# A change to a kernel

A Trainium2 kernel in Tile. Each change is traced through the code before it is run; then its result is given, and at the end why.

## The inputs

From the reference program:

~~~python
D_MODEL = 1024
BATCH = 1
SEQ = 256
DEPTH = 2
CHUNK = 64
Q_BLOCK = 128
EPS = 1e-6
NEG = -1e30
FOX_HEADS = 4
FOX_DIM = 64
DIFF_HEADS = 4
DIFF_QK = 64
DIFF_V = 2 * DIFF_QK
MLA_HEADS = 4
MLA_NOPE = 64
MLA_ROPE = 32
MLA_V = 64
MLA_Q_RANK = 256
MLA_KV_RANK = 128
ROPE_THETA = 10000.0
D_FF = 2816
CONV_W = 3
MIX_WIDTH = FOX_HEADS * FOX_DIM + DIFF_HEADS * DIFF_V + MLA_HEADS * MLA_V
IN_SIZES = (FOX_HEADS * FOX_DIM, FOX_HEADS * FOX_DIM, FOX_HEADS * FOX_DIM, FOX_HEADS,
            DIFF_HEADS * 2 * DIFF_QK, DIFF_HEADS * 2 * DIFF_QK, DIFF_HEADS * DIFF_V,
            MLA_Q_RANK, MLA_KV_RANK, MLA_ROPE)
IN_COLS = sum(IN_SIZES)
RET_HEAD_DIM = 128
RET_WIDTH = D_MODEL // 2
RET_HEADS = RET_WIDTH // RET_HEAD_DIM
HGRN_HEAD_DIM = 128
HGRN_WIDTH = D_MODEL - RET_WIDTH
HGRN_HEADS = HGRN_WIDTH // HGRN_HEAD_DIM
MIX_WIDTH_2 = RET_WIDTH + HGRN_WIDTH
IN_WIDTHS = [RET_WIDTH] * 4 + [HGRN_WIDTH] * 5
IN_COLS_2 = sum(IN_WIDTHS)
RET_CHUNK = 128
HGRN_CHUNK = 64
def setup_inputs(seed=0):
    out = dict(first_inputs(seed))
    for name, value in second_inputs(seed + 1).items():
        if name != "x":
            out[name + "_2"] = value
    return out
def setup_inputs(seed=0):
    import zlib
    import numpy as np
    out = dict(_drawn_inputs(seed))
    spreads = {}
    factors = {'q_norm_g': 8.0,
     'kv_norm_g': 6.026,
     'ret_norm_g_2': 3.542,
     'hgrn_norm_g_2': 3.692,
     'lower_bounds_2': 5.873,
     'norm2_g_2': 2.732,
     'final_norm_g_2': 2.824}
    for name, (base, spread) in spreads.items():
        noise = np.random.default_rng([zlib.crc32(name.encode()), seed]).standard_normal(out[name].shape)
        drawn = base * np.exp(spread * noise) if base else spread * noise
        out[name] = __import__('jax').numpy.asarray(drawn.astype(out[name].dtype))
    for name, factor in factors.items():
        out[name] = (out[name] * factor).astype(out[name].dtype)
    return out
~~~

## The kernel

This version passes the check below. Parts that the changes do not touch are left out, as marked.

~~~python
import math
from contextlib import ExitStack
import numpy as np
import concourse.bass as bass
import concourse.tile as tile
from concourse import mybir
from concourse._compat import with_exitstack
F32 = mybir.dt.float32
F32R = mybir.dt.float32r
U8 = mybir.dt.uint8
AF = mybir.ActivationFunctionType
OP = mybir.AluOpType
AX = mybir.AxisListType
PSUM = bass.MemoryType.PSUM
T = 256
D = 1024
KD = D // 128
DFF = 2816
# ... lines 19 to 24 stand in the diff
def host_constants():
    f = np.float32
    c = {}
    p = np.arange(128)
    t = np.arange(T)
    c["ident"] = np.eye(128, dtype=f)
# ... lines 31 to 56 left out
    c["iota32"] = np.broadcast_to(np.arange(32, dtype=f), (128, 32))
    return {k: np.ascontiguousarray(v) for k, v in c.items()}
def halves(n=2):
    return [(slice(i * 128, i * 128 + 128)) for i in range(n)]
def interleave(dense, chain):
# ... lines 62 to 68 stand in the diff
        active = [g for g in active if next(g, StopIteration) is not StopIteration]
# ... lines 70 to 76 stand in the diff
    def __init__(self, ctx, tc, a):
        self.ctx, self.tc, self.nc, self.a = ctx, tc, tc.nc, a
        self.C = self.pool(ctx, "consts")
        self.S = self.pool(ctx, "small", 8)
        self.pa = self.pool(ctx, "pacc", 4, space=PSUM)
        self.pm = self.pool(ctx, "pmm", 4, space=PSUM)
        self.n = 0
    def pool(self, ctx, name, bufs=1, **kw):
        return ctx.enter_context(self.tc.tile_pool(name=name, bufs=bufs, reuse_waits="tile", **kw))
    def nm(self, s):
        self.n += 1
        return f"{s}_{self.n}"
    def til(self, P, shape, tag, bufs=1, dt=F32):
        return P.tile(shape, dt, tag=tag, name=self.nm(tag), bufs=bufs)
    def acc(self):
        return self.pa.tile([128, 512], F32, tag="acc", name=self.nm("acc"))
    def mm(self):
        return self.pm.tile([128, 512], F32, tag="mm", name=self.nm("mm"))
    def small(self, n, tag="sm"):
        return self.S.tile([128, n], F32, tag=f"{tag}{n}", name=self.nm("sm"))
    def col(self, r):
        return self.pc[:, r:r + 1]
    def ring(self, ctx, name, size, **kw):
        self.RAW, self.ring_size, self.ring_next = self.pool(ctx, name, **kw), size, 0
    def raw(self, src, kc, n):
        t = self.RAW.tile([128, kc, n], F32, tag=f"raw{self.ring_next % self.ring_size}", name=self.nm("raw"))
# ... lines 103 to 111 stand in the diff
            h, l = (self.W.tile([128, u, n], F32R, tag=f"w{(self.w_next + j) % self.w_size}", name=self.nm("w" + "hl"[j]))
                    for j in range(2))
            self.w_next += 2
            r = raw[:, i * u:i * u + u]
            nc.scalar.copy(h, r)
            nc.vector.tensor_sub(l, r, h.bitcast(F32))
            parts.append((h, l))
        return lambda k: (parts[k // u][0][:, k % u], parts[k // u][1][:, k % u])
    def split_x(self, h, l, src, scale=None):
        nc = self.nc
        if scale is None:
            nc.scalar.copy(h, src)
            nc.vector.tensor_sub(l, src, h.bitcast(F32))
        else:
            nc.scalar.activation(h, src, AF.Copy, scale=scale)
            nc.vector.scalar_tensor_tensor(l, src, scale, h.bitcast(F32), OP.mult, OP.subtract)
    def mm_T(self, out, w, ft, x, kc=8):
        nc = self.nc
        for k in range(kc):
            wh, wl = w(k)
            xh, xl = x(k)
# ... lines 133 to 136 left out
    def mm_tok(self, out, x, m, w, c0, n, start, stop):
        nc = self.nc
        (wh, wl), (xh, xl) = w, x
        a, b = xh[:, m * 128:m * 128 + 128], xl[:, m * 128:m * 128 + 128]
        nc.tensor.matmul(out, lhsT=a, rhs=wh[:, c0:c0 + n], start=start, stop=False)
        nc.tensor.matmul(out, lhsT=a, rhs=wl[:, c0:c0 + n], start=False, stop=False)
        nc.tensor.matmul(out, lhsT=b, rhs=wh[:, c0:c0 + n], start=False, stop=stop)
    def item_T(self, w_in, c0, X, done):
        def run(w):
            ps = self.acc()
# ... lines 147 to 155 stand in the diff
                    acc.extend(self.acc() for m in range(2))
                for k in range(4):
                    for m in range(2):
# ... lines 159 to 213 stand in the diff
        self.x = C.tile([128, 2, D], F32, name="x_res")
        for m in range(2):
            nc.sync.dma_start(self.x[:, m], a["x"][0, m * 128:m * 128 + 128, :])
        self.ident = C.tile([128, 128], F32, name="ident")
        nc.sync.dma_start(self.ident, a["ident"])
# ... lines 219 to 233 left out
    def const(self, P, name, shape, dt=F32):
# ... lines 235 to 237 left out
    def setup_a(self, P):
# ... lines 239 to 243 left out
        self.tri = self.const(P, "tri", [128, 2, T])
        self.fmask = self.const(P, "fmask", [128, 384])
# ... lines 246 to 249 left out
        fb = a["fgate_b"]
        self.fb = P.tile([128, 2, 4], F32, name="fgate_b")
        q.dma_start(self.fb, bass.AP(tensor=fb.tensor, offset=fb.offset, ap=[[0, 128], [4, 2], [1, 4]]))
        pr = P.tile([128, 2, 2, 64], F32, name="lam_pr")
# ... lines 254 to 270 left out
        ps = self.mm()
        for l in range(2):
            crow = self.X.tile([44, 4, 128], F32, tag="xs", name=self.nm("crow"))
# ... lines 274 to 279 left out
    def softmax(self, A, ps, bias, tag):
# ... lines 281 to 285 left out
        for m, (c, n) in enumerate(((0, 128), (128, 256))):
            nc.vector.tensor_tensor_reduce(ns[:, c:c + n], ps[:, c:c + n], bias[:, c:c + n], -1.0, BIG,
                                           OP.add, OP.min, accum_out=mx[:, m:m + 1])
            nc.scalar.activation(p[:, c:c + n], ns[:, c:c + n], AF.Exp, bias=mx[:, m:m + 1], scale=-1.0,
                                 accum_out=rs[:, m:m + 1])
        return p, rs
    def transpose_p(self, A, p):
        nc = self.nc
        ps = self.mm()
        for b in range(3):
            nc.tensor.transpose(ps[:, b * 128:b * 128 + 128], p[:, b * 128:b * 128 + 128], self.ident)
        pt = self.til(A, [128, 384], "pt", 3)
        nc.scalar.copy(pt, ps[:, :384])
        return pt
# ... lines 300 to 306 stand in the diff
        def pair(k0):
            if k0 not in o_pairs:
                o_pairs[k0] = (self.til(self.X, [128, 2, T], "oh", 3, F32R), self.til(self.X, [128, 2, T], "ol", 3, F32R))
            return o_pairs[k0]
        wq = tile_([128, 2, 384], "wq")
        nc.sync.dma_start(wq, a["w_uq"][i].rearrange("(k p) c -> p k c", p=128))
        wkv = tile_([128, 4, 2, 64], "wkv")
        nc.sync.dma_start(wkv, a["w_ukv"][i].rearrange("p (h a d) -> p h a d", h=4, a=2))
        cq, ckv = tile_([128, 2, 256], "cq"), tile_([128, 2, 128], "ckv")
# ... lines 316 to 319 left out
        vm, qs = tile_([128, 2, 256], "vm"), tile_([128, 2, 4, 96], "qs")
        def latent_in(acc):
# ... lines 322 to 324 left out
            ss = self.small(4, "ss")
            for m in range(2):
                nc.scalar.activation(cq[:, m], acc[m][:, 0:256], AF.Square, scale=1.0 / 16, accum_out=ss[:, m:m + 1])
                nc.scalar.activation(ckv[:, m], acc[m][:, 256:384], AF.Square, scale=128.0 ** -0.5,
                                     accum_out=ss[:, 2 + m:3 + m])
            ms = self.small(4)
# ... lines 331 to 336 left out
        def latent():
# ... lines 338 to 350 left out
            for m in range(2):
# ... lines 352 to 355 left out
                pv = ps[:, :384].rearrange("p (h d) -> p h d", h=4)
# ... lines 357 to 377 left out
        dq, dk = tile_([128, 4, T], "dq"), tile_([128, 4, T], "dk")
        dv = tile_([128, 2, 512], "dv")
        def to_sb(dst, scale):
            return lambda ps: nc.scalar.activation(dst.rearrange("p a b -> p (a b)"), ps, AF.Copy, scale=scale)
        def dv_in(acc):
            for m in range(2):
# ... lines 384 to 397 stand in the diff
                        nc.scalar.activation(dst[b, 2 * ft + j], ps[b, ft * T:ft * T + T], AF.Copy, scale=scale)
# ... lines 399 to 411 stand in the diff
                    for j in range(2):
                        base, b = 64 * (1 - j), s * 2 + pr
# ... lines 414 to 428 stand in the diff
            for h in hs:
                ps = self.mm()
                nc.tensor.matmul(ps[:, 0:128], lhsT=q(h)[:, 0:128], rhs=k(h)[:, 0:128], start=True, stop=True)
                nc.tensor.matmul(ps[:, 128:384], lhsT=q(h)[:, 128:256], rhs=k(h), start=True, stop=True)
                sm.append(self.softmax(A, ps, bias, "0"))
            yield
            pts = []
            for p, rs in sm:
                ri = self.small(2)
                nc.vector.reciprocal(ri, rs)
                for m, (c, n) in enumerate(QT):
                    nc.vector.tensor_scalar(p[:, c:c + n], p[:, c:c + n], ri[:, m:m + 1], None, OP.mult)
                pts.append(self.transpose_p(A, p))
            yield
            po = self.mm()
            for kb in range(2):
                for j, h in enumerate(hs):
                    nc.tensor.matmul(po[64 * j:64 * j + 64, kb * 128:T], lhsT=v(kb, h),
                                     rhs=pts[j][:, 2 * kb * 128:2 * kb * 128 + T - kb * 128],
                                     start=kb == 0, stop=kb == 1, tile_position=(0, 64 * j))
            oh, ol = pair(k0)
            self.split_x(oh[:, pr], ol[:, pr], po[:, :T])
        def attend_diff(h):
# ... lines 452 to 475 left out
            ss = self.small(2, "ss")
            od = tile_([128, 2, 128], "od", 2)
            for m in range(2):
                nc.scalar.activation(od[:, m], po[:, m * 128:m * 128 + 128], AF.Square, scale=128.0 ** -0.5,
                                     accum_out=ss[:, m:m + 1])
            nc.vector.tensor_copy(od.rearrange("p a b -> p (a b)"), po[:, :T])
            ms = self.small(2)
# ... lines 483 to 485 left out
            for m in range(2):
                nc.vector.tensor_scalar(od[:, m], od[:, m], r[:, m:m + 1], None, OP.mult)
            ps = self.mm()
            for m in range(2):
                nc.tensor.transpose(ps[:, m * 128:m * 128 + 128], od[:, m], self.ident)
            oh, ol = pair(2 + h // 2 * 2)
# ... lines 492 to 510 stand in the diff
            return self.split_w(w[k0 * 128:k0 * 128 + 256, :].rearrange("(k p) c -> p k c", p=128), 2, D)
        def item(j):
            last = j == len(order) - 2
            ks = order[j:] if last else order[j:j + 1]
            def run(ws):
# ... lines 516 to 522 stand in the diff
        prods = [((h[:, k], l[:, k]), w(k)) for (h, l), w in blocks for k in range(2)]
        if not last:
            for j, (x, w) in enumerate(prods):
                for m in range(2):
                    for n in range(2):
                        self.mm_tok(acc[m][n], x, m, w, n * 512, 512, first and j == 0, False)
# ... lines 529 to 535 left out
    def rope_a_apply(self, A, dst, src, which, m, nh):
        nc = self.nc
        tab = self.rope_a[:, which, m]
        bc = lambda c0, n: tab[:, None, c0:c0 + n].to_broadcast([128, nh, n])
        t = self.til(A, [128, nh, 32], f"rope{nh}", 2)
        nc.vector.tensor_tensor(t[:, :, 0:16], src[:, :, 16:32], bc(32, 16), OP.mult)
        nc.vector.tensor_tensor(t[:, :, 16:32], src[:, :, 0:16], bc(48, 16), OP.mult)
        nc.vector.tensor_tensor(dst, src, bc(0, 32), OP.mult)
        nc.vector.tensor_add(dst, dst, t)
# ... lines 545 to 558 stand in the diff
                y.append(self.til(A, [128, 2, T], f"y{s}", 2))
                for j in range(2):
                    ft = s * 22 + b * 2 + j
                    cw = lambda r: self.cv[:, i, r, ft:ft + 1]
                    pj, yj = ps[s][:, j * T:j * T + T], y[s][:, j]
                    nc.scalar.activation(yj, pj, AF.Identity, bias=cw(3), scale=cw(2))
# ... lines 565 to 573 left out
        def weights(b):
            return self.split_w(w_down[b * 256:b * 256 + 256, :].rearrange("(k p) c -> p k c", p=128), 2, D)
        H = {}
        for b in range(NB):
            H[b] = up(b)
            if b >= LAG:
                self.tok_block(acc, [(H.pop(b - LAG), weights(b - LAG))], b == LAG, False)
        for b in range(NB - LAG, NB - 2):
            self.tok_block(acc, [(H.pop(b), weights(b))], False, False)
        self.tok_block(acc, [(H[b], weights(b)) for b in (NB - 2, NB - 1)], False, True)
    def final_norm(self, P, g):
        nc = self.nc
# ... lines 586 to 592 stand in the diff
    def setup_b(self, P):
        nc = self.nc
        self.rope_b = self.const(P, "rope_b", [128, 2, T])
        self.perm = self.const(P, "perm", [128, 128])
        self.decay = self.const(P, "decay", [128, 4, 384])
        self.iota32 = self.const(P, "iota32", [128, 32])
# ... lines 599 to 617 left out
        self.lb = P.tile([128, 4], F32, name="lb")
        nc.vector.tensor_add(self.lb, e[:, 0], e[:, 1])
        nc.vector.tensor_sub(self.lb, self.lb, e[:, 0])
        self.omlb = P.tile([128, 4], F32, name="omlb")
        nc.vector.tensor_scalar(self.omlb, self.lb, -1.0, 1.0, OP.mult, OP.add)
# ... lines 623 to 629 stand in the diff
        o_pairs = {}
        def pair(k0):
            if k0 not in o_pairs:
# ... lines 633 to 639 stand in the diff
        def f_in(d, half):
# ... lines 641 to 651 stand in the diff
            return done
        def q_in(half):
            hs = slice(2 * half, 2 * half + 2)
            def done(ps):
                sg = tile_([128, 512], "sg", 2)
# ... lines 657 to 664 stand in the diff
            return bass.AP(tensor=zz.tensor, offset=zz.offset,
                           ap=[list(zz.ap[0]), [step + 4 * T, 2], [2 * step, n // (2 * step)], [1, step]])
        def recurrence():
            for m in range(2):
                ps = self.mm()
# ... lines 670 to 673 left out
            for j in range(7):
# ... lines 675 to 678 left out
                for m in range(2):
                    ps = self.mm()
                    for h in range(4):
                        nc.tensor.matmul(iv(ps[:, h * 128:h * 128 + 128]), lhsT=KC[:, h, TS[m]],
                                         rhs=zview(ZQ, h * T + m * 128, 128, h_), start=True, stop=True)
                    nc.vector.copy_predicated(AT[:, m, :, TS[m]],
# ... lines 685 to 701 stand in the diff
                for h in range(4):
                    nc.tensor.matmul(ps[:, h * 128:h * 128 + 128], lhsT=ZK[:, m, h, TS[m]],
                                     rhs=ZQ[:, 1 - m, h, TS[1 - m]], start=True, stop=True)
                nc.scalar.copy(AT[:, m, :, TS[1 - m]], ps.rearrange("p (h t) -> p h t", h=4))
        def recurrence_out():
            o.append(self.til(self.X, [128, 2, 512], "xs"))
            for m in range(2):
# ... lines 709 to 713 left out
                ss = self.small(1, "ss")
                nc.scalar.activation(o[0][:, m], ph, AF.Square, scale=512.0 ** -0.5, accum_out=ss)
                ms = self.small(1)
# ... lines 717 to 720 left out
        def recurrence_gate():
            for m in range(2):
                nc.vector.tensor_mul(o[0][:, m], o[0][:, m], val["hg"][:, m])
            yield
            for pr in range(2):
                ps = self.mm()
                oh, ol = pair(4 + 2 * pr)
                for j in range(2):
                    for m in range(2):
# ... lines 730 to 739 stand in the diff
                nc.tensor.matmul(sw, lhsT=self.perm, rhs=raw, start=True, stop=True)
                bc = lambda r: self.rope_b[:, None, r].to_broadcast([128, 2, T])
                tmp = tile_([128, 2, T], "tmp", 2)
                nc.vector.tensor_tensor(tmp, sw.rearrange("p (h t) -> p h t", h=2), bc(1), OP.mult)
                nc.vector.tensor_tensor(dst, raw.rearrange("p (h t) -> p h t", h=2), bc(0), OP.mult)
                nc.vector.tensor_add(dst, dst, tmp)
            return done
        def copy_in(name, tag):
            def done(acc):
                dst = val[name] = tile_([128, 2, 512], tag)
                for m in range(2):
                    nc.scalar.copy(dst[:, m], acc[m])
            return done
        def silu_in(name, tag):
            def done(acc):
                dst = val[name] = tile_([128, 2, 512], tag)
                for m in range(2):
                    nc.scalar.activation(dst[:, m], acc[m], AF.Sigmoid)
                    nc.vector.tensor_mul(dst[:, m], dst[:, m], acc[m])
            return done
# ... lines 760 to 766 stand in the diff
                                        self.decay[:, h, 128 - 128 * s:384 - 128 * s], OP.mult)
            yield
            po = self.mm()
            for m in range(2):
                for s in range(2):
                    nc.tensor.matmul(po[:, m * 128:m * 128 + 128], lhsT=ra[:, s, TS[m]],
                                     rhs=val["rv"][:, s, h * 128:h * 128 + 128], start=s == 0, stop=s == 1)
            ss = self.small(2, "ss")
            od = tile_([128, 2, 128], "od", 2)
            for m in range(2):
                nc.scalar.activation(od[:, m], po[:, m * 128:m * 128 + 128], AF.Square, scale=128.0 ** -0.5,
                                     accum_out=ss[:, m:m + 1])
            ms = self.small(2)
            nc.vector.tensor_scalar(ms, ss, EPS, None, OP.add)
            r = self.rpow(ms, 2)
            for m in range(2):
                nc.vector.scalar_tensor_tensor(od[:, m], po[:, m * 128:m * 128 + 128], r[:, m:m + 1],
                                               val["rg"][:, m, h * 128:h * 128 + 128], OP.mult, OP.mult)
            yield
            ps = self.mm()
            for m in range(2):
# ... lines 788 to 822 stand in the diff
        lT = A.tile([16, T], F32, tag="wk", name=self.nm("lT"))
        nc.vector.tensor_copy(lT, lp[0:16, :T])
        lp = self.mm()
        for m in range(2):
            nc.tensor.transpose(lp[:, m * 16:m * 16 + 16], lT[:, TS[m]], self.ident[:16, :16])
        lv = lp[:, :32].rearrange("p (m e) -> p m e", m=2)
        nmx = self.small(2, "mx")
        nc.vector.tensor_reduce(nmx, lv, AX.X, OP.max, negate=True)
# ... lines 831 to 837 left out
        ps = self.mm()
# ... lines 839 to 849 left out
        ps = self.mm()
# ... lines 851 to 893 left out
        for g in range(4):
            G = [self.acc() for n in range(2)]
            U = [self.acc() for n in range(2)]
            for k in range(KD):
                rows = slice(k * 128, k * 128 + 128)
                xl = lambda e: xe[:, k, (4 * g + e) * 32:(4 * g + e) * 32 + 32]
# ... lines 900 to 916 left out
            for n in range(2):
                nc.scalar.copy(ye[:, n * 512:n * 512 + 512], Y[n])
            for m in range(2):
                for n in range(2):
                    ps = self.mm()
                    nc.tensor.matmul(ps, lhsT=gt[:, g, TS[m]], rhs=ye[:, n * 512:n * 512 + 512], start=True, stop=True)
# ... lines 923 to 928 stand in the diff
        nc = self.nc
        self.setup()
        with ExitStack() as sw:
            self.weight_pools(sw, "a")
            with ExitStack() as s:
                CA = self.pool(s, "consts_a")
                for i in range(2):
                    with ExitStack() as s2:
                        A = self.pool(s2, f"mix_a{i}")
                        self.X = self.pool(s2, f"mix_ax{i}")
                        self.mixer_a(i, A, CA)
                    with ExitStack() as s2:
                        A = self.pool(s2, f"ff_a{i}")
                        self.X = self.pool(s2, f"ff_ax{i}")
                        self.ff_a(i, A)
# ... lines 944 to 951 stand in the diff
            self.weight_pools(sw, "b")
            self.run_mixer_b(1)
        self.run_experts(1)
        with ExitStack() as s2:
            self.final_norm(self.pool(s2, "norm_b"), self.a["final_norm_g_2"])
# ... lines 957 to 993 left out
~~~

## The check

Each version is built for the chip and then run in the instruction-level simulator with its race detector on. The run must end, and the outputs must be finite and agree with the reference within bounds. A version can fail by a data race, a semaphore race, a deadlock, NaN or inf, wrong values, a read of memory that it has not written, or a refusal by the build. The simulator fills memory that was never written with NaN and refuses most reads of bytes that still belong to an earlier tile. Tile gives a tile its slot at its first write; tiles of one tag take their slots in the order in which the code first writes them, while other ready work may be reordered; a deadlock over slots is found when the kernel is built. The race detector takes semaphore waits and drains, with what follows from them, as order. Queue order serves between TensorE's matmuls and transposes, except in the row-tile case below; on another engine it does not order a compute instruction's write after an earlier compute instruction's read, whatever the distance. It also counts as data races, when nothing orders them, two engines on one PSUM bank and 32-partition quadrant, reads included; two matmuls from different row tiles of one tiling mode into one bank and quadrant; and two Pool instructions in which different Q7 cores both read or both write the same 16 partitions, the cores being counted from each operand's start partition. A wait on an engine's compute instruction covers its earlier compute instructions. Most reads of SBUF or PSUM bytes last written under another tensor's name are refused, padding included.

## Change 1, to the kernel above

~~~diff
--- before.py
+++ after.py
@@ -19,6 +19,7 @@
 NEG = -1e30
 EPS = 1e-6
 BIG = 3.0e38
+FENCE = (1, 4)
 R_LN1, R_LN2, R_DIFF, R_QN, R_KVN = 0, 16, 32, 34, 38
 R_N1, R_N2, R_RET, R_HGRN, R_LB = 40, 56, 72, 80, 88
 N_ROWS = 96
@@ -62,7 +63,7 @@
     active, step, ready = [], 0, None
     chain = list(chain)
     if dense:
-        ready = dense[0][0]()
+        ready = dense[0][0](0)
     while step < len(dense) or active or chain:
         active = [g() for n, g in chain if n == step] + active
         chain = [(n, g) for n, g in chain if n > step]
@@ -70,7 +71,7 @@
         if step < len(dense):
             now = ready
             if step + 1 < len(dense):
-                ready = dense[step + 1][0]()
+                ready = dense[step + 1][0](step + 1)
             dense[step][1](now)
         step += 1
 class Net:
@@ -103,9 +104,16 @@
         self.ring_next += 1
         self.nc.sync.dma_start(t, src)
         return t
-    def split_w(self, src, kc, n):
+    def split_w(self, src, kc, n, step=0):
         nc = self.nc
         raw = self.raw(src, kc, n)
+        with ExitStack() as st:
+            if FENCE[0] <= step < FENCE[1]:
+                for ins in self.fence:
+                    st.enter_context(self.tc.issue_after(ins))
+            return self.split_parts(raw, kc, n)
+    def split_parts(self, raw, kc, n):
+        nc = self.nc
         u = kc // 2
         parts = []
         for i in range(2):
@@ -147,9 +155,13 @@
             for ft in range(2):
                 self.mm_T(ps[:, ft * T:ft * T + T], w, ft, X)
             done(ps)
-        return [(lambda: self.split_w(w_in[:, c0:c0 + 256].rearrange("(k p) c -> p k c", p=128), 8, 256), run)]
-    def items_tok(self, w_in, c0, n, X, done):
+        return [(lambda step: self.split_w(w_in[:, c0:c0 + 256].rearrange("(k p) c -> p k c", p=128), 8, 256, step),
+                 run)]
+    def items_tok(self, w_in, c0, n, X, done, whole=False):
         acc = []
+        def weights(kk, step):
+            return self.split_w(w_in[kk * 512:kk * 512 + 512, c0:c0 + n].rearrange("(k p) c -> p k c", p=128), 4, n,
+                                step)
         def item(kk):
             def run(w):
                 if kk == 0:
@@ -159,55 +171,69 @@
                         self.mm_tok(acc[m][:, :n], X(kk * 4 + k), m, w(k), 0, n, kk + k == 0, kk * 4 + k == 7)
                 if kk == 1:
                     done(acc)
-            return (lambda: self.split_w(w_in[kk * 512:kk * 512 + 512, c0:c0 + n]
-                                         .rearrange("(k p) c -> p k c", p=128), 4, n), run)
-        return [item(0), item(1)]
-    def proj_T(self, w_in, c0, X):
-        out = []
-        interleave(self.item_T(w_in, c0, X, out.append), [])
-        return out[0]
-    def proj_tok(self, w_in, c0, n, X):
-        out = []
-        interleave(self.items_tok(w_in, c0, n, X, out.append), [])
-        return out[0]
+            return (lambda step: weights(kk, step), run)
+        def run_whole(ws):
+            acc.extend(self.acc() for m in range(2))
+            for m in range(2):
+                for k in range(8):
+                    self.mm_tok(acc[m][:, :n], X(k), m, ws[k // 4](k % 4), 0, n, k == 0, k == 7)
+            done(acc)
+        return [(lambda step: [weights(kk, step) for kk in range(2)], run_whole)] if whole else [item(0), item(1)]
     def rpow(self, ms, k):
         r = self.small(k)
         self.nc.gpsimd.tensor_tensor(r, ms, self.mhalf[:, :k], OP.pow)
         return r
-    def token_rstd(self, m, junk):
+    def token_ms(self, src, junk):
         nc = self.nc
         ss = self.small(2, "ss")
         for n in range(2):
-            c = slice(n * 512, n * 512 + 512)
-            nc.scalar.activation(junk[:, c], self.x[:, m, c], AF.Square, scale=D ** -0.5, accum_out=ss[:, n:n + 1])
+            nc.scalar.activation(junk(n), src[:, n * 512:n * 512 + 512], AF.Square, scale=D ** -0.5,
+                                 accum_out=ss[:, n:n + 1])
         ms = self.small(1)
-        nc.vector.scalar_tensor_tensor(ms, ss[:, 0:1], EPS, ss[:, 1:2], OP.add, OP.add)
+        nc.vector.tensor_scalar(ms, ss[:, 0:1], ss[:, 1:2], None, OP.add)
+        return ms
+    def token_rstd(self, src, junk):
+        ms = self.token_ms(src, junk)
+        self.nc.vector.tensor_scalar(ms, ms, EPS, None, OP.add)
         return self.rpow(ms, 1)
-    def token_norm(self, P):
-        nc = self.nc
+    def gain(self, g):
+        t = self.G.tile([128, D], F32, tag="g", name=self.nm("gain"), bufs=2)
+        self.nc.gpsimd.dma_start(t, bass.AP(tensor=g.tensor, offset=g.offset, ap=[[0, 128], [1, D]]))
+        return t
+    def norm_T(self, P, g, before=None):
+        nc = self.nc
+        N = [slice(n * 512, n * 512 + 512) for n in range(2)]
+        gb = self.gain(before) if before is not None else None
+        g = self.gain(g)
         xs = self.til(P, [128, 2, D], "xs")
-        for m in range(2):
-            r = self.token_rstd(m, xs[:, m])
-            for n in range(2):
-                c = slice(n * 512, n * 512 + 512)
-                nc.vector.tensor_scalar(xs[:, m, c], self.x[:, m, c], r, None, OP.mult)
-        return xs
-    def transposed(self, xs):
-        for kk in range(KD // 2):
-            ps = self.mm()
-            for m in range(2):
-                for j in range(2):
-                    k = kk * 2 + j
-                    self.nc.tensor.transpose(ps[:, j * T + m * 128:j * T + m * 128 + 128],
-                                             xs[:, m, k * 128:k * 128 + 128], self.ident)
-            for j in range(2):
-                yield kk * 2 + j, ps[:, j * T:j * T + T]
-    def norm_T(self, P, row):
-        xs = self.token_norm(P)
         xh = self.til(P, [128, KD, T], "xh", dt=F32R)
         xl = self.til(P, [128, KD, T], "xl", dt=F32R)
-        for k, ps in self.transposed(xs):
-            self.split_x(xh[:, k], xl[:, k], ps, self.col(row + k))
+        for m in range(2):
+            x = self.x[:, m]
+            if gb is None:
+                r = self.token_rstd(x, lambda n: xs[:, m, N[n]])
+                for c in N:
+                    nc.vector.scalar_tensor_tensor(xs[:, m, c], x[:, c], r, g[:, c], OP.mult, OP.mult)
+            else:
+                r1 = self.token_rstd(x, lambda n: self.mm())
+                for c in N:
+                    nc.vector.tensor_mul(xs[:, m, c], x[:, c], gb[:, c])
+                ms = self.token_ms(xs[:, m], lambda n: self.mm())
+                nc.vector.tensor_scalar(ms, ms, r1, r1, OP.mult, OP.mult)
+                nc.vector.tensor_scalar(ms, ms, EPS, None, OP.add)
+                r = self.rpow(ms, 1)
+                nc.vector.tensor_mul(r, r, r1)
+                for c in N:
+                    nc.scalar.activation(x[:, c], xs[:, m, c], AF.Copy, scale=r1)
+                    nc.vector.scalar_tensor_tensor(xs[:, m, c], xs[:, m, c], r, g[:, c], OP.mult, OP.mult)
+            for kk in range(2):
+                ps = self.mm()
+                for j in range(4):
+                    k = kk * 4 + j
+                    nc.tensor.transpose(ps[:, j * 128:j * 128 + 128], xs[:, m, k * 128:k * 128 + 128], self.ident)
+                h, l = (z[:, kk * 4:kk * 4 + 4, m * 128:m * 128 + 128] for z in (xh, xl))
+                pv = ps.rearrange("p (j t) -> p j t", j=4)
+                self.fence = [nc.scalar.copy(h, pv).ins, nc.vector.tensor_sub(l, pv, h.bitcast(F32)).ins]
         return lambda k: (xh[:, k], xl[:, k])
     def setup(self):
         nc, a, C = self.nc, self.a, self.C
@@ -300,7 +326,7 @@
     def mixer_a(self, i, A, CA):
         nc, a = self.nc, self.a
         w_in = a["w_in"][i]
-        X = self.norm_T(self.X, R_LN1 + i * 8)
+        X = self.norm_T(self.X, a["ln1_g"][i])
         tile_ = lambda shape, tag, bufs=1, dt=F32: self.til(A, shape, tag, bufs, dt)
         QT = ((0, 128), (128, 256))
         o_pairs = {}
@@ -384,14 +410,15 @@
                 nc.scalar.copy(dv[:, m], acc[m])
             if i == 0:
                 self.setup_conv(CA, A)
-        fv = tile_([128, 2, 260], "fv")
-        fq, fk = tile_([128, 4, T], "fq"), tile_([128, 4, T], "fk")
+        fin = {}
         nlf = tile_([128, 2, 4], "nlf")
         def fv_in(acc):
-            for m in range(2):
-                nc.vector.tensor_copy(fv[:, m], acc[m][:, :260])
-        def fqk_in(dst, scale):
+            fin["v"] = tile_([128, 2, 260], "cq")
+            for m in range(2):
+                nc.vector.tensor_copy(fin["v"][:, m], acc[m][:, :260])
+        def fqk_in(name, tag, scale):
             def done(ps):
+                dst = fin[name] = tile_([128, 4, T], tag)
                 for ft in range(2):
                     for j in range(2):
                         b = slice(64 * j, 64 * j + 64)
@@ -399,13 +426,13 @@
             return done
         def gates():
             z, e = tile_([128, 2, 4], "z"), tile_([128, 2, 4], "e")
-            nc.vector.tensor_tensor(z, fv[:, :, 256:260], self.fb[:, None, i, :].to_broadcast([128, 2, 4]), OP.add)
+            nc.vector.tensor_tensor(z, fin["v"][:, :, 256:260], self.fb[:, None, i, :].to_broadcast([128, 2, 4]), OP.add)
             nc.scalar.activation(e, z, AF.Abs)
             nc.scalar.activation(e, e, AF.Exp, scale=-1.0)
             nc.scalar.activation(e, e, AF.Ln, bias=1.0)
             nc.vector.tensor_scalar(z, z, 0.0, None, OP.min)
             nc.vector.tensor_sub(nlf, e, z)
-            wc = self.til(self.X, [128, 2, 4, 128], "xs")
+            wc = fin["w"] = self.til(self.X, [128, 2, 4, 128], "xs")
             nc.gpsimd.memset(wc, 0.0)
             for s in range(2):
                 for pr in range(2):
@@ -414,15 +441,17 @@
                         nc.gpsimd.tensor_copy(wc[:, :, b, base + s], nlf[:, :, 2 * pr + j])
                         nc.gpsimd.memset(wc[0:1, 0, b, base + 1 - s:base + 2 - s], -1.0 if s == 0 else 1.0)
             yield
-            for s, dst in ((0, fk), (1, fq)):
-                for pr in range(2):
-                    ps = self.mm()
-                    for m in range(2):
-                        nc.tensor.matmul(ps[:, :T], lhsT=wc[:, m, s * 2 + pr], rhs=self.tri[:, m], start=m == 0,
-                                         stop=m == 1)
-                    for j in range(2):
-                        b = slice(64 * (1 - j), 64 * (1 - j) + 64)
-                        nc.vector.tensor_copy(dst[b, 2 * pr + j], ps[b, :T])
+        def forget(pr):
+            ps = self.mm()
+            for s, dst in ((0, fin["k"]), (1, fin["q"])):
+                for m in range(2):
+                    nc.tensor.matmul(ps[:, s * T:s * T + T], lhsT=fin["w"][:, m, s * 2 + pr], rhs=self.tri[:, m],
+                                     start=m == 0, stop=m == 1)
+                for j in range(2):
+                    b = slice(64 * (1 - j), 64 * (1 - j) + 64)
+                    nc.vector.tensor_copy(dst[b, 2 * pr + j], ps[b, s * T:s * T + T])
+            yield from attend(0, pr, lambda h: fin["q"][:, h], lambda h: fin["k"][:, h], self.fmask,
+                              lambda m, h: fin["v"][:, m, h * 64:h * 64 + 64])
         def attend(k0, pr, q, k, bias, v):
             hs = (2 * pr, 2 * pr + 1)
             sm = []
@@ -492,19 +521,17 @@
             self.split_x(oh[:, h % 2], ol[:, h % 2], ps[:, :T], self.dg[:, i:i + 1])
         mla = lambda pr: attend(6, pr, lambda h: qT[:, h], lambda h: kT[:, h], self.cmask,
                                 lambda m, h: vm[:, m, h * 64:h * 64 + 64])
-        fox = lambda pr: attend(0, pr, lambda h: fq[:, h], lambda h: fk[:, h], self.fmask,
-                                lambda m, h: fv[:, m, h * 64:h * 64 + 64])
-        dense = self.items_tok(w_in, 2308, 416, X, latent_in) + self.items_tok(w_in, 1796, 512, X, dv_in)
+        dense = self.items_tok(w_in, 2308, 416, X, latent_in, True) + self.items_tok(w_in, 1796, 512, X, dv_in)
         for half in range(2):
             hs = slice(2 * half, 2 * half + 2)
             dense += self.item_T(w_in, 772 + 256 * half, X, to_sb(dq[:, hs], 0.125))
             dense += self.item_T(w_in, 1284 + 256 * half, X, to_sb(dk[:, hs], 1.0))
         dense += self.items_tok(w_in, 512, 260, X, fv_in)
-        dense += self.item_T(w_in, 0, X, fqk_in(fq, 0.125)) + self.item_T(w_in, 256, X, fqk_in(fk, 1.0))
+        dense += self.item_T(w_in, 0, X, fqk_in("q", "qs", 0.125)) + self.item_T(w_in, 256, X, fqk_in("k", "wq", 1.0))
         dense += self.items_out(a["w_o"][i], pair, (6, 2, 4, 0))
-        interleave(dense, [(2, latent)] + [(6 + pr, lambda pr=pr: mla(pr)) for pr in range(2)] +
-                   [(7 + h, lambda h=h: attend_diff(h)) for h in range(4)] + [(10, gates)] +
-                   [(12, lambda pr=pr: fox(pr)) for pr in range(2)])
+        interleave(dense, [(1, latent)] + [(5 + pr, lambda pr=pr: mla(pr)) for pr in range(2)] +
+                   [(6 + h, lambda h=h: attend_diff(h)) for h in range(4)] + [(9, gates)] +
+                   [(11, lambda pr=pr: forget(pr)) for pr in range(2)])
     def items_out(self, w, pair, order):
         acc = []
         def weights(k0):
@@ -516,7 +543,7 @@
                 if j == 0:
                     acc.extend([self.acc() for n in range(2)] for m in range(2))
                 self.tok_block(acc, [(pair(k0), w_) for k0, w_ in zip(ks, ws)], j == 0, last)
-            return (lambda: [weights(k0) for k0 in ks], run)
+            return (lambda step: [weights(k0) for k0 in ks], run)
         return [item(j) for j in range(len(order) - 1)]
     def tok_block(self, acc, blocks, first, last):
         nc = self.nc
@@ -545,14 +572,14 @@
     def ff_a(self, i, A):
         nc, a = self.nc, self.a
         w_up, w_down = a["w_up"][i], a["w_down"][i]
-        X = self.norm_T(self.X, R_LN2 + i * 8)
+        X = self.norm_T(self.X, a["ln2_g"][i])
         acc = [[self.acc() for n in range(2)] for m in range(2)]
         NB, LAG = DFF // 256, 3
         def up(b):
             ps, y = [], []
             for s in range(2):
                 w = self.split_w(w_up[:, s * DFF + b * 256:s * DFF + b * 256 + 256]
-                                 .rearrange("(k p) c -> p k c", p=128), 8, 256)
+                                 .rearrange("(k p) c -> p k c", p=128), 8, 256, b)
                 ps.append(self.mm())
                 for j in range(2):
                     self.mm_T(ps[s][:, j * T:j * T + T], w, j, X)
@@ -586,7 +613,7 @@
         t = self.til(P, [128, 2, D], "xs")
         nc.gpsimd.dma_start(t[:, 0], bass.AP(tensor=g.tensor, offset=g.offset, ap=[[0, 128], [1, D]]))
         for m in range(2):
-            r = self.token_rstd(m, t[:, 1])
+            r = self.token_rstd(self.x[:, m], lambda n: t[:, 1, n * 512:n * 512 + 512])
             for n in range(2):
                 c = slice(n * 512, n * 512 + 512)
                 nc.vector.scalar_tensor_tensor(self.x[:, m, c], self.x[:, m, c], r, t[:, 0, c], OP.mult, OP.mult)
@@ -623,7 +650,7 @@
     def mixer_b(self, i, A):
         nc, a = self.nc, self.a
         w_in = a["w_in_2"][i]
-        X = self.norm_T(self.X, R_N1 + i * 8)
+        X = self.norm_T(self.X, a["norm1_g_2"][i], a["final_g"] if i == 0 else None)
         tile_ = lambda shape, tag, bufs=1, dt=F32: self.til(A, shape, tag, bufs, dt)
         cs = 128.0 ** -0.5
         TS = halves()
@@ -633,7 +660,7 @@
                 o_pairs[k0] = (self.til(self.X, [128, 2, T], "oh", 3, F32R), self.til(self.X, [128, 2, T], "ol", 3, F32R))
             return o_pairs[k0]
         ZQ, ZK = tile_([128, 2, 4, T], "ZQ"), tile_([128, 2, 4, T], "ZK")
-        F = [tile_([128, 2, 4, T >> j], f"F{j % 2}") for j in range(7)]
+        F = [[tile_([128, 4, T], f"F0{d}") for d in range(2)]]
         q2, ks = tile_([128, 4, T], "q2"), tile_([128, 4, T], "ks")
         AT = tile_([128, 2, 4, T], "AT")
         o = []
@@ -641,11 +668,11 @@
             hs = slice(2 * half, 2 * half + 2)
             def done(ps):
                 pv = ps.rearrange("p (h t) -> p h t", h=2)
-                nc.scalar.activation(F[0][:, d, hs], pv, AF.Sigmoid)
+                nc.scalar.activation(F[0][d][:, hs], pv, AF.Sigmoid)
                 nc.scalar.activation(ZK[:, 1 - d, hs], pv, AF.Sigmoid, scale=-1.0)
                 if i > 0:
                     for h in (2 * half, 2 * half + 1):
-                        nc.vector.tensor_scalar(F[0][:, d, h], F[0][:, d, h], self.omlb[:, h:h + 1],
+                        nc.vector.tensor_scalar(F[0][d][:, h], F[0][d][:, h], self.omlb[:, h:h + 1],
                                                 self.lb[:, h:h + 1], OP.mult, OP.add)
                         nc.vector.tensor_scalar(ZK[:, 1 - d, h], ZK[:, 1 - d, h], self.omlb[:, h:h + 1], None,
                                                 OP.mult)
@@ -657,8 +684,8 @@
                 nc.scalar.activation(sg, ps, AF.Sigmoid)
                 nc.gpsimd.tensor_tensor(ks[:, hs], ZK[:, 0, hs], ZK[:, 1, hs], OP.add)
                 nc.vector.scalar_tensor_tensor(q2[:, hs].rearrange("p a b -> p (a b)"), ps, cs, sg, OP.mult, OP.mult)
-                nc.vector.tensor_tensor(ZQ[:, :, hs], F[0][:, :, hs], q2[:, None, hs].to_broadcast([128, 2, 2, T]),
-                                        OP.mult)
+                for d in range(2):
+                    nc.vector.tensor_tensor(ZQ[:, d, hs], F[0][d][:, hs], q2[:, hs], OP.mult)
             return done
         def zview(z, off, n, step):
             zz = z.rearrange("p d h t -> p (d h t)")[:, off:off + 1]
@@ -685,17 +712,26 @@
                                               self.level[:, None, j, :].to_broadcast([128, 4, 128]),
                                               ps.rearrange("p (h t) -> p h t", h=4))
                 nh = 4 * T // (2 * h_)
-                Fv = F[j].rearrange("p d h (n two) -> p d (h n) two", two=2)
+                Fv = [f.rearrange("p h (n two) -> p (h n) two", two=2) for f in F[j]]
                 Qv = ZQ.rearrange("p d h t -> p d (h t)").rearrange("p d (n two r) -> p d n two r", two=2, r=h_)
                 Kv = ZK.rearrange("p d h t -> p d (h t)").rearrange("p d (n two r) -> p d n two r", two=2, r=h_)
-                for eng, dst, f in ((nc.gpsimd, Kv[:, 0, :, 0, :], Fv[:, 1, :, 1:2]),
-                                    (nc.vector, Kv[:, 1, :, 1, :], Fv[:, 0, :, 0:1]),
-                                    (nc.vector, Qv[:, 0, :, 0, :], Fv[:, 0, :, 1:2]),
-                                    (nc.vector, Qv[:, 1, :, 1, :], Fv[:, 1, :, 0:1])):
+                for eng, dst, f in ((nc.gpsimd, Kv[:, 0, :, 0, :], Fv[1][:, :, 1:2]),
+                                    (nc.vector, Kv[:, 1, :, 1, :], Fv[0][:, :, 0:1]),
+                                    (nc.vector, Qv[:, 0, :, 0, :], Fv[0][:, :, 1:2]),
+                                    (nc.vector, Qv[:, 1, :, 1, :], Fv[1][:, :, 0:1])):
                     eng.tensor_tensor(dst, dst, f.to_broadcast([128, nh, h_]), OP.mult)
                 if j < 6:
-                    nc.vector.tensor_tensor(F[j + 1].rearrange("p d h n -> p d (h n)"), Fv[:, :, :, 0],
-                                            Fv[:, :, :, 1], OP.mult)
+                    f = tile_([128, 2, 4, T >> j + 1], f"F{2 - (j + 1) % 2}")
+                    F.append([f[:, d] for d in range(2)])
+                    if j == 0:
+                        for d in range(2):
+                            nc.vector.tensor_tensor(f[:, d].rearrange("p h n -> p (h n)"), Fv[d][:, :, 0],
+                                                    Fv[d][:, :, 1], OP.mult)
+                    else:
+                        fv = fw.rearrange("p d h (n two) -> p d (h n) two", two=2)
+                        nc.vector.tensor_tensor(f.rearrange("p d h n -> p d (h n)"), fv[:, :, :, 0], fv[:, :, :, 1],
+                                                OP.mult)
+                    fw = f
                 yield
             for m in range(2):
                 ps = self.mm()
@@ -730,10 +766,12 @@
                         nc.tensor.transpose(ps[:, j * T + m * 128:j * T + m * 128 + 128],
                                             o[0][:, m, (2 * pr + j) * 128:(2 * pr + j) * 128 + 128], self.ident)
                     self.split_x(oh[:, j], ol[:, j], ps[:, j * T:j * T + T], self.col(R_HGRN + 4 * i + 2 * pr + j))
-        rq, rk = tile_([128, 4, T], "rq"), tile_([128, 4, T], "rk")
         val = {}
-        def rope_in(dst):
+        def rope_in(name, half):
             def done(ps):
+                if half == 0:
+                    val[name] = self.til(self.X, [128, 4, T], "xs") if name == "rq" else tile_([128, 4, T], "F01")
+                dst = val[name][:, 2 * half:2 * half + 2]
                 raw = tile_([128, 512], "sg", 2)
                 nc.scalar.copy(raw, ps)
                 sw = self.mm()
@@ -760,7 +798,7 @@
         def retention(h):
             ps = self.mm()
             for s in range(2):
-                nc.tensor.matmul(ps[:, s * T:s * T + T], lhsT=rk[:, h, TS[s]], rhs=rq[:, h], start=True, stop=True)
+                nc.tensor.matmul(ps[:, s * T:s * T + T], lhsT=val["rk"][:, h, TS[s]], rhs=val["rq"][:, h], start=True, stop=True)
             ra = tile_([128, 2, T], "tmp", 2)
             for s in range(2):
                 nc.vector.tensor_tensor(ra[:, s], ps[:, s * T:s * T + T],
@@ -788,35 +826,43 @@
                 nc.tensor.transpose(ps[:, TS[m]], od[:, m], self.ident)
             oh, ol = pair(h // 2 * 2)
             self.split_x(oh[:, h % 2], ol[:, h % 2], ps[:, :T], self.col(R_RET + 4 * i + h))
-        dense = []
+        dense = self.items_tok(w_in, 1024, 512, X, copy_in("rv", "rv"), True)
         for d, c0 in ((1, 2560), (0, 3072)):
             for half in range(2):
                 dense += self.item_T(w_in, c0 + 256 * half, X, f_in(d, half))
         for half in range(2):
             dense += self.item_T(w_in, 2048 + 256 * half, X, q_in(half))
-        for c0, dst in ((0, rq), (512, rk)):
+        for c0, name in ((0, "rq"), (512, "rk")):
             for half in range(2):
-                dense += self.item_T(w_in, c0 + 256 * half, X, rope_in(dst[:, 2 * half:2 * half + 2]))
-        dense += self.items_tok(w_in, 1024, 512, X, copy_in("rv", "rv"))
-        dense += self.items_tok(w_in, 1536, 512, X, silu_in("rg", "rg"))
+                dense += self.item_T(w_in, c0 + 256 * half, X, rope_in(name, half))
+        dense += self.items_tok(w_in, 1536, 512, X, silu_in("rg", "F00"))
         dense += self.items_tok(w_in, 3584, 512, X, copy_in("hv", "ks"))
         dense += self.items_tok(w_in, 4096, 512, X, silu_in("hg", "q2"))
         dense += self.items_out(a["w_out_2"][i], pair, (0, 2, 4, 6))
-        interleave(dense, [(6, recurrence)] + [(14 + h, lambda h=h: retention(h)) for h in range(4)] +
-                   [(17, recurrence_out), (18, recurrence_gate)])
+        interleave(dense, [(7, recurrence)] + [(12 + h, lambda h=h: retention(h)) for h in range(4)] +
+                   [(16, recurrence_out), (17, recurrence_gate)])
     def experts(self, i, A):
         nc, a = self.nc, self.a
         tile_ = lambda shape, tag, bufs=1, dt=F32: self.til(A, shape, tag, bufs, dt)
         gc = lambda k: self.col(R_N2 + i * 8 + k)
         TS = halves()
         wr = self.wr[:, i]
-        xs = self.token_norm(self.X)
+        xs = self.til(self.X, [128, 2, D], "xs")
+        for m in range(2):
+            r = self.token_rstd(self.x[:, m], lambda n: xs[:, m, n * 512:n * 512 + 512])
+            for n in range(2):
+                c = slice(n * 512, n * 512 + 512)
+                nc.vector.tensor_scalar(xs[:, m, c], self.x[:, m, c], r, None, OP.mult)
         xT = self.til(self.X, [128, KD, T], "xe")
-        for k, ps in self.transposed(xs):
-            if k % 2:
-                nc.scalar.activation(xT[:, k], ps, AF.Copy, scale=gc(k))
-            else:
-                nc.vector.tensor_scalar(xT[:, k], ps, gc(k), None, OP.mult)
+        for kk in range(KD // 2):
+            ps = self.mm()
+            for m in range(2):
+                for j in range(2):
+                    k = kk * 2 + j
+                    nc.tensor.transpose(ps[:, j * T + m * 128:j * T + m * 128 + 128], xs[:, m, k * 128:k * 128 + 128],
+                                        self.ident)
+            nc.scalar.activation(xT[:, 2 * kk], ps[:, :T], AF.Copy, scale=gc(2 * kk))
+            nc.vector.tensor_scalar(xT[:, 2 * kk + 1], ps[:, T:], gc(2 * kk + 1), None, OP.mult)
         lp = self.mm()
         for k in range(KD):
             nc.tensor.matmul(lp[0:16, :T], lhsT=wr[:, k], rhs=xT[:, k], start=k == 0, stop=k == KD - 1)
@@ -923,6 +969,7 @@
                     xv = self.x[:, m, n * 512:n * 512 + 512]
                     nc.vector.tensor_add(xv, xv, ps)
     def weight_pools(self, ctx, name):
+        self.G = self.pool(ctx, f"gains_{name}", side="right")
         self.ring(ctx, f"raw_{name}", 3, side="right")
         self.W, self.w_size, self.w_next = self.pool(ctx, f"split_{name}", side="right"), 12, 0
     def run(self, out):
@@ -944,8 +991,6 @@
             s = self.ctx
             CB = self.pool(s, "consts_b")
             self.setup_b(CB)
-            with ExitStack() as s2:
-                self.final_norm(self.pool(s2, "norm_a"), self.a["final_g"])
             self.run_mixer_b(0)
         self.run_experts(0)
         with ExitStack() as sw:
~~~

### Trace

1. Hunks, in order.
- `FENCE = (1, 4)`; `interleave` passes the step number to each weight loader.
- `split_w` gets `step`, and its W-ring writes go under `issue_after` for steps 1 to 3.
- `item_T`/`items_tok` take `step`; a `whole` form holds two weight blocks at once. `proj_T`/`proj_tok` are removed.
- `token_ms`, `token_rstd`, `gain` (pool G, tag "g", 2 slots of 4 KiB) and a new `norm_T` working per token half, with an optional earlier norm.
- mixer_a: fv, fq, fk move to tags "cq", "qs", "wq"; the forget matmuls move into `forget(pr)`; chain steps drop by one.
- ff_a and final_norm: new calls. mixer_b: F[0] becomes F00 and F01, later F tiles use F1/F2, rq goes to X "xs", rk to F01, rg to F00, and rv comes first.
- experts: inlined norm and transposes. weight_pools adds G; run drops the middle final_norm.

2. W ring, 12 slots, 4 per `split_w`. Could the whole item starve it? Loader 0 takes slots 0-7. Loader 1 is called before `dense[0][1](now)` and takes 8-11, making 12 live. Loader 2 then takes 0-3, after run 0 was traced. The last output item takes 8 beside the 4 of the item before it: also 12. Raw slots 0, 1, 2, then 0 again: each is read inside its own `split_w`. No slot waits on a reader that comes later in the code.

3. Fence. `self.fence` is set at each norm's last `scalar.copy`/`vector.tensor_sub`. mixer_a, ff_a and mixer_b each call `norm_T` before any `split_w`, so the attribute exists. The added edges run from earlier traced instructions to later ones on the same engine. The fence instructions need xs, the gain and an mm bank, none of which needs a fenced weight. Step 0 blocks are unfenced and use earlier ring slots. Is there a cycle? The added edges all point forward in code order, and the fence instructions they wait for need no fenced weight, so they close none.

4. `norm_T` without `before`. ACT writes its junk to xs[:, m, N[n]], then DVE overwrites those bytes with x·r·g. Four transposes fill columns 0-511 of one mm bank; `pv` is [128,4,128] and h is xh[:, kk*4:kk*4+4, m*128:...], the same shape. For m=0,1 and kk=0,1 all 8 × 256 elements of xh and xl are written. The ACT and DVE reads of the bank are ordered because the subtraction reads h. The gain used to be a column scale on the transposed tile; it now multiplies along D before transposing, which is the same product.

5. `norm_T` with `before`. r1 = (ms(x)+EPS)^-0.5, xs = x·g1, ms = mean(xs²)·r1², plus EPS, power -0.5, times r1. x becomes xs·r1, the former final_norm result; xs becomes xs·r1·r2·g. Could the in-place write to xs overtake the ACT read that fills x? The activation is traced first on the same bytes, so the tracked WAR makes DVE wait. Junk goes to fp32 mm tiles of [128,512]: ACT may write 4-byte PSUM elements, and nobody reads them. Tag sm1 takes four tiles per m against 8 slots. gb and g are two tiles in two slots. Scalars r1, r are [128,1] fp32 operands, legal on both engines.

6. Gain DMA: partition step 0, contiguous row of 1024, from the Pool queue with no cast. The declarations of `ln1_g`, `ln2_g` and `norm1_g_2` are not printed; `final_g` was already read.

7. mixer_a schedule. Dense: 0 latent, 1-2 dv, 3-6 dq/dk, 7-8 fv, 9 fq, 10 fk, 11-13 out. latent starts at 1 after latent_in at 0; mla starts at 5, still four steps later. attend_diff(0) at 6 has dq/dk half 0 (3, 4); attend_diff(2) at 8 has half 1 (5, 6). gates at 9 has fin["v"] from 8. forget at 11 has q from 9, k from 10, and fin["w"] from 9. Part of `latent` is left out, but its outputs are needed by mla at 5, ahead of the reuse of cq at 8, qs at 9 and wq at 10.

8. Does forget still fill fk and fq before use? fqk_in writes rows 64j of plane 2ft+j; forget writes rows 64(1-j) of planes 2pr+j, both before `yield from attend`, which reads only heads 2pr and 2pr+1. All 128 rows are covered. In the PSUM bank, group s=0 ends with stop at m=1 before s=1 starts at columns 256-511. The later `start` clears bits, not data. DVE reads of s=0 beside PE writes of s=1 share a bank, and the bank tracker serializes them.

9. Output pairs, 3 slots: 6, 2, 4, then 0. Pair 0 is first written in stage 3 of attend at step 13, after dense 11 read pair 6. The last item (4, 0) is dense 13, after that stage. wc holds "xs" until 11, and no later xs appears in the printed mixer_a code.

10. Space for mixer_a per partition: removed 2080+4096+4096 = 10272. Added: cq 2080-2048 = 32, qs 1024, wq 1024, G 8192, total 10272. Net zero. mixer_b: removed rq, rk, rg 12288; F goes from 12288 to 4096+4096+4096+2048 = 14336; with G 8192 the net is -2048. ff_a gains 8192, and its total cannot be formed from the printed lines. Experts run with G closed.

11. mixer_b schedule: 0 rv, 1-4 f, 5-6 q, 7-8 rq, 9-10 rk, 11-12 rg, 13-14 hv, 15-16 hg, 17-19 out. recurrence at 7 has all F, ZQ, ks. Its j=0 pass at 7 is the last printed reader of F00/F01; rk enters F01 at 9, rg enters F00 at 12. retention(0) at 12 has rq and rk, and reads rg at 13. retention(3) reads rq at 15; recurrence_out writes o to the same "xs" at 16. Its seven yields cover 7-13, the tail is 14, before o. hv enters ks at 14 and hg enters q2 at 16; gate at 17 reads hg.

12. mixer_b pairs: 0 at 14, 2 at 16, 4 and 6 at 18. Pair 6 takes pair 0's slot, read by dense 17. Item 19 reads 4 and 6. In order.

13. F loop. `T >> j + 1` parses as T >> (j+1). j=0: f is [2,4,128] in F1 from Fv[d] of [128,512,2]. j=1: F2, [2,4,64]. j=2: F1 again, whose old tile was last read at j=1. j=5 makes F[6] of [2,4,4] in F2; at j=6, nh = 1024/128 = 8 and Fv is [128,8,2]. `fw` is set at j=0 before its first use at j=1. Shapes hold.

14. Experts: ACT reads ps[:, :T] and DVE ps[:, T:] of one bank, which the tracker keeps apart; even and odd k cover all 8 planes with `gc(2*kk)` and `gc(2*kk+1)`.

15. Weighing. No printed line yields a fault. The riskiest new access is rq sharing "xs" with o, closed by retention(3) at step 15 ahead of recurrence_out at 16; next is the full 12-slot ring. What remains is the undisplayed gain names and the ff_a space. The forecast is that the version passes.

Verdict before the run: it passes the check (chance of passing: 84 in 100).

### Result

The version passed the check.

## Why change 1 passed

A near version read memory that it had not written, or went out of bounds:

~~~text
RuntimeError: Attempt to read data for sbuf tensor qs_223_1100 (id: 196) accessed memory that's potentially conflicting with
  - qs_26_176 (line 91, id: 31)
~~~

From that version to this one (the hunks that bear on the fault; one other is left out):

~~~diff
--- before.py
+++ after.py
@@ -442,13 +442,15 @@
                         nc.gpsimd.memset(wc[0:1, 0, b, base + 1 - s:base + 2 - s], -1.0 if s == 0 else 1.0)
             yield
+        def forget(pr):
+            ps = self.mm()
             for s, dst in ((0, fin["k"]), (1, fin["q"])):
-                for pr in range(2):
-                    ps = self.mm()
-                    for m in range(2):
-                        nc.tensor.matmul(ps[:, :T], lhsT=wc[:, m, s * 2 + pr], rhs=self.tri[:, m], start=m == 0,
-                                         stop=m == 1)
-                    for j in range(2):
-                        b = slice(64 * (1 - j), 64 * (1 - j) + 64)
-                        nc.vector.tensor_copy(dst[b, 2 * pr + j], ps[b, :T])
+                for m in range(2):
+                    nc.tensor.matmul(ps[:, s * T:s * T + T], lhsT=fin["w"][:, m, s * 2 + pr], rhs=self.tri[:, m],
+                                     start=m == 0, stop=m == 1)
+                for j in range(2):
+                    b = slice(64 * (1 - j), 64 * (1 - j) + 64)
+                    nc.vector.tensor_copy(dst[b, 2 * pr + j], ps[b, s * T:s * T + T])
+            yield from attend(0, pr, lambda h: fin["q"][:, h], lambda h: fin["k"][:, h], self.fmask,
+                              lambda m, h: fin["v"][:, m, h * 64:h * 64 + 64])
         def attend(k0, pr, q, k, bias, v):
             hs = (2 * pr, 2 * pr + 1)
@@ -520,6 +522,4 @@
         mla = lambda pr: attend(6, pr, lambda h: qT[:, h], lambda h: kT[:, h], self.cmask,
                                 lambda m, h: vm[:, m, h * 64:h * 64 + 64])
-        fox = lambda pr: attend(0, pr, lambda h: fin["q"][:, h], lambda h: fin["k"][:, h], self.fmask,
-                                lambda m, h: fin["v"][:, m, h * 64:h * 64 + 64])
         dense = self.items_tok(w_in, 2308, 416, X, latent_in, True) + self.items_tok(w_in, 1796, 512, X, dv_in)
         for half in range(2):
@@ -531,6 +531,6 @@
         dense += self.items_out(a["w_o"][i], pair, (6, 2, 4, 0))
         interleave(dense, [(1, latent)] + [(5 + pr, lambda pr=pr: mla(pr)) for pr in range(2)] +
-                   [(6 + h, lambda h=h: attend_diff(h)) for h in range(4)] + [(10, gates)] +
-                   [(11, lambda pr=pr: fox(pr)) for pr in range(2)])
+                   [(6 + h, lambda h=h: attend_diff(h)) for h in range(4)] + [(9, gates)] +
+                   [(11, lambda pr=pr: forget(pr)) for pr in range(2)])
     def items_out(self, w, pair, order):
         acc = []
~~~

The place most likely to break is the forget rows of `fin["q"]` and `fin["k"]`. The input projection fills rows `64*j` of each head; rows `64 * (1 - j)` come from the tri matmuls, and `attend` reads all 128.

In the near version the tri matmuls were the second stage of `gates`, started at 10, so they ran at 11, where `fox` also started. `active = [g() for n, g in chain if n == step] + active` puts new generators first, so `fox` issued its score matmuls before those rows were written. The tile had just taken the "qs" slot of the old latent tile. The message, `qs_223_1100` against `qs_26_176`, shows a read of bytes still belonging to that tile; that the score matmul is the reader is likely, since no instruction is named.

Here `forget(pr)` writes both missing row halves for heads `2 * pr` and `2 * pr + 1`, then runs `yield from attend(...)`. Code order inside one generator keeps write before read. The kernel before the change had `gates` at 10 and `fox` at 12, so the second stage at 11 came first.

The deciding rule is the message's: most reads of bytes that still belong to an earlier tile are refused, this one among them. The order comes from the code.

On a chip. No chip run of this version is shown, and a pass in the simulator leaves that open.

The trace in hindsight. Step 8 decided it: it asked whether forget fills fk and fq before use and closed this with the writes standing before `yield from attend`. It did not mention that new generators run ahead of active ones, which is what broke the near version. Recounted: rows, pair steps, ring slots, F shapes and the sums 10272 and -2048 agree with the code. 

Steps 7, 9 and 11 rest partly on left-out lines of `latent`, `attend_diff`, `recurrence` and `recurrence_out`. Steps 6 and 10 left open the gain names and the ff_a space; the pass settles both for the build. Step 15 ranked rq's use of "xs" as riskiest; no printed run tests that access separately.

To carry over. When a tile becomes a late tenant of a shared tag and several staged generators fill it in parts, list each part's writer and reader by step, and within one step by the scheduler's order, which here runs newly started generators first.
